# A change to a kernel

A Trainium2 kernel in raw Bass. Each change is traced through the code before it is run; then its result is given, and at the end why.

## The inputs

From the reference program:

~~~python
D_MODEL = 1024
BATCH = 1
SEQ = 256
DEPTH = 1
GDN_HEADS = 4
GDN_HEAD_DIM = 128
MLSTM_HEADS = 4
MLSTM_HEAD_DIM = 128
GDN_W = GDN_HEADS * GDN_HEAD_DIM
MLSTM_W = MLSTM_HEADS * MLSTM_HEAD_DIM
CONV_WIDTH = 4
GDN_CHUNK = 64
MLSTM_CHUNK = 64
PROJ_SIZES = (3 * GDN_W, GDN_W, GDN_HEADS, GDN_HEADS,
              2 * MLSTM_W, MLSTM_W, MLSTM_W, MLSTM_HEADS, MLSTM_HEADS)
PROJ_DIM = sum(PROJ_SIZES)
MEM_TOKENS = 256
XA_HEADS = 4
XA_HEAD_DIM = D_MODEL // XA_HEADS
PEER_HEADS = 8
PEER_N_KEYS = 128
PEER_N_EXPERTS = PEER_N_KEYS * PEER_N_KEYS
PEER_TOPK = 16
PEER_HALF = 128
PEER_QUERY_DIM = 2 * PEER_HALF
PEER_BLOCK = 128
NORM_EPS = 1e-6
DEPTH_2 = 2
N_A_LAYERS = DEPTH_2 // 2
N_B_LAYERS = DEPTH_2 - N_A_LAYERS
DN_ALPHA = (2.0 * DEPTH_2) ** 0.25
DN_BETA = (8.0 * DEPTH_2) ** -0.25
LN_EPS = 1e-5
FFN_DIM = int(math.ceil(8 * D_MODEL / 3 / 256)) * 256
SGU_HIDDEN = 4 * D_MODEL
SGU_HALF = SGU_HIDDEN // 2
SGU_GROUPS = 8
SGU_GROUP_DIM = SGU_HALF // SGU_GROUPS
def setup_inputs(seed=0):
    out = dict(first_inputs(seed))
    for name, value in second_inputs(seed + 1).items():
        if name != "x":
            out[name + "_2"] = value
    return out
def setup_inputs(seed=0):
    import zlib
    import numpy as np
    out = dict(_drawn_inputs(seed))
    spreads = {}
    factors = {'norm_mix_w': 5.847,
     'gdn_norm_w': 8.0,
     'mlstm_i_bias': 23.307,
     'mlstm_norm_w': 54.413,
     'norm_xa_w': 8.0,
     'norm_mem_w': 8.0,
     'norm_ffn_w': 64.0,
     'norm_final_w': 24.575,
     'rel_table_2': 3.962,
     'sgu_ln_g_2': 8.0,
     'sgu_ln_b_2': 51.489,
     'sgu_b_s_2': 4.709,
     'cmp_b1_2': 24.497}
    for name, (base, spread) in spreads.items():
        noise = np.random.default_rng([zlib.crc32(name.encode()), seed]).standard_normal(out[name].shape)
        drawn = base * np.exp(spread * noise) if base else spread * noise
        out[name] = jnp.asarray(drawn.astype(out[name].dtype))
    for name, factor in factors.items():
        out[name] = (out[name] * factor).astype(out[name].dtype)
    return out
~~~

## The kernel

This version passes the check below. Parts that the changes do not touch are left out, as marked.

~~~python
from contextlib import ExitStack, contextmanager
import numpy as np
import concourse.bass as bass
from concourse import mybir
F32 = mybir.dt.float32
U32 = mybir.dt.uint32
F32R = mybir.dt.float32r
ALU = mybir.AluOpType
ACT = mybir.ActivationFunctionType
AX_X = mybir.AxisListType.X
P = 128
D = 1024
SEQ = 256
TILES = SEQ // P
DC = D // P
COLS = 256
SLOT = DC * COLS
RING = 3
BUFFERS = 3
# ... lines 20 to 23 left out
HD = 128
CHUNK = 64
NCHUNK = SEQ // CHUNK
GW = HEADS * HD
PAIRS = HEADS * TILES
PEER_HEADS = 8
# ... lines 30 to 33 left out
SGU_HALF = 2048
# ... lines 35 to 63 left out
        ends = np.arange(NCMP)[None, :] * CMP_STRIDE + CMP_LEN - 1
# ... lines 65 to 79 left out
class Signals:
    def __init__(self, nc, ctx, size):
        self.pools = [[ctx.enter_context(nc.semaphore(f"stage_{'even' if n == 0 else 'odd'}_{m}"))
                       for m in range(size)] for n in range(2)]
        self.stage = 0
        self.taken = 0
    def new(self):
        self.taken += 1
        return self.pools[self.stage % 2][self.taken - 1]
    def next_stage(self):
        self.stage += 1
        self.taken = 0
# ... lines 92 to 95 left out
class Weights:
    def __init__(self, ring, loaded, used):
        self.ring, self.loaded, self.used = ring, loaded, used
        self.segments = []
        self.count = 0
        self.issued = 0
        self.taken = 0
        self.hold = 1 << 30
# ... lines 104 to 111 left out
    def slot(self, g):
        return self.ring[:, g % RING, :]
    def panel(self, g):
        return self.ring[:, g % RING, :].rearrange("p (c n) -> p c n", c=DC)
    def rows(self, g):
        return self.ring[:, g % RING, :].rearrange("p (r n) -> p r n", r=2)
    def _one(self, sp, g, source, unit, turn):
        r = g % RING
        if g >= RING:
            sp.wait_ge(self.used[r], turn)
        src = source(unit)
# ... lines 123 to 125 left out
        sp.dma_start(dst, src).then_inc(self.loaded[r], 16)
    def issue(self, sp, end):
        end = min(end, self.count)
        while self.issued < end:
            g = self.issued
            start, units, sources = [s for s in self.segments if s[0] <= g][-1]
            per = len(sources)
            body = RING // per
            u, k = divmod(g - start, per)
            last = min(start + units * per, end)
            turns = (last - g) // RING
            if k == 0 and per == RING and turns >= 3 and g >= RING:
                with sp.Fori(0, turns) as i:
                    for b in range(body):
                        for kk in range(per):
                            at = g + b * per + kk
                            self._one(sp, at, sources[kk], u + b + body * i, at // RING + i)
                self.issued += turns * RING
            else:
                self._one(sp, g, sources[k], u, g // RING)
                self.issued += 1
class Split:
    def __init__(self, k, ctx, name, shape):
        self.hi = k.sb(ctx, name + "_hi", shape, F32R)
        self.lo = k.sb(ctx, name + "_lo", shape, F32R)
    def at(self, *index):
        return self.hi[index], self.lo[index]
# ... lines 153 to 162 stand in the diff
            act.wait_ge(self.eaten, n - BUFFERS + 1 + per * i)
        for half in range(2):
# ... lines 165 to 174 stand in the diff
    def ready(self, pe, n, i=0, per=0):
        g = self.g0 + n
        pe.wait_ge(self.k.w.used[g % RING], g // RING + per // RING * i + 1)
    def panel(self, n):
        return [self.parts[:, n % BUFFERS, q, :].rearrange("p (c n) -> p c n", c=DC) for q in range(2)]
    def rows(self, n):
# ... lines 181 to 186 stand in the diff
    pe.matmul(out, lh, rl, start=False, stop=False)
    return pe.matmul(out, ll, rh, start=False, stop=stop)
def split_high(act, dst, src, scale=1.0):
    return act.activation(dst, src, ACT.Copy, scale=scale)
def split_low(dve, dst, src, hi, scale=1.0):
    return dve.scalar_tensor_tensor(dst, src, scale, hi.bitcast(F32), ALU.mult, ALU.subtract)
class Program:
# ... lines 194 to 199 stand in the diff
        used = [ctx.enter_context(nc.semaphore(f"slot_used_{r}")) for r in range(RING)]
        self.w = Weights(ring, loaded, used)
        self.x = self.sb(ctx, "x_natural", [P, TILES, D])
        self.xT = Split(self, ctx, "x_transposed", [P, DC, SEQ])
        self.ident = self.sb(ctx, "ident", [P, P])
        self.ones = self.sb(ctx, "ones", [P, P])
        self.cols = self.sb(ctx, "parameter_columns", [P, 120])
        self.eps = self.sb(ctx, "epsilons", [P, 2])
        self.stored = ctx.enter_context(nc.semaphore("output_stored"))
        self.expert_landed = [ctx.enter_context(nc.semaphore(f"expert_rows_landed_{n}")) for n in range(6)]
        self.bias_stored = ctx.enter_context(nc.semaphore("bias_rows_stored"))
        self.bias_spread = ctx.enter_context(nc.semaphore("bias_spread"))
        self.boot = ctx.enter_context(nc.semaphore("booted"))
        self.psum = ctx.enter_context(nc.psum_tensor("banks", [P, 8, 512], F32))
    def sb(self, ctx, name, shape, dt=F32):
        self.names[name] = self.names.get(name, 0) + 1
        if self.names[name] > 1:
            name = f"{name}_{self.names[name]}"
        return ctx.enter_context(self.nc.sbuf_tensor(name, shape, dt))
    def dump(self, name, src):
        if name in self.dumps:
            with self.stage() as block:
                done = self.sig.new()
# ... lines 223 to 238 left out
def use_slot(pe, k, g, turn=None):
    pe.wait_ge(k.w.loaded[g % RING], 16 * ((g // RING if turn is None else turn) + 1))
def used_slot(engine, k, g, turn=None):
    engine.wait_ge(k.w.used[g % RING], (g // RING if turn is None else turn) + 1)
# ... lines 243 to 253 left out
def load_parameters(k):
    a = k.a
    rows = [(a["norm_mix_w"][0], DC), (a["norm_xa_w"][0], DC), (a["norm_mem_w"][0], DC), (a["norm_ffn_w"][0], DC)]
    at = 0
    with ExitStack() as ctx, k.stage() as block:
# ... lines 259 to 268 left out
        def _(act):
            n = 0
            for v, chunks in rows:
# ... lines 272 to 281 left out
        def _(pe):
            pe.wait_ge(landed, 48)
            pe.wait_ge(rows_landed, 16 * (len(rows) + 9))
            pe.transpose(k.psum[:, 0, 0:116], raw[0:116, :], k.ident[0:116, 0:116]).then_inc(turned, 1)
        @block.vector
        def _(dve):
            dve.memset(k.eps[:, 0:1], EPS).then_inc(k.boot, 1)
            dve.memset(k.eps[:, 1:2], LN_EPS).then_inc(k.boot, 1)
            dve.wait_ge(turned, 1)
            dve.tensor_copy(k.cols[:, 0:116], k.psum[:, 0, 0:116]).then_inc(k.boot, 1)
        @block.gpsimd
# ... lines 293 to 300 stand in the diff
            ins.then_inc(ready, 1)
def norm_transpose(k, src, dst, col):
    with ExitStack() as ctx, k.stage() as block:
        xn = k.sb(ctx, "normed", [P, TILES, D])
        stat = k.sb(ctx, "row_stats", [P, 3, TILES])
        turned = k.sb(ctx, "normed_T", [P, 4, 4, P])
        squares, rooted, recip, normed, banks, weighted, high, written = (k.sig.new() for _ in range(8))
# ... lines 308 to 311 left out
        def _(act):
            for i in range(TILES):
                act.activation(xn[:, i, :], src[:, i, :], ACT.Square, accum_out=stat[:, 0, i:i + 1]).then_inc(squares, 1)
            act.wait_ge(squares, TILES)
            act.activation(stat[:, 1, :], stat[:, 0, :], ACT.Sqrt, bias=k.eps[:, 0:1], scale=1.0 / D).then_inc(rooted, 1)
            for b in range(4):
                act.wait_ge(weighted, b + 1)
                split_high(act, dst.hi[bank_part(b)], turned[:, b, :, :]).then_inc(high, 1)
        @block.vector
        def _(dve):
            dve.wait_ge(rooted, 1)
            dve.reciprocal(stat[:, 2, :], stat[:, 1, :]).then_inc(recip, 1)
            dve.wait_ge(recip, 1)
            for i in range(TILES):
                dve.tensor_scalar(xn[:, i, :], src[:, i, :], stat[:, 2, i:i + 1], None, ALU.mult).then_inc(normed, 1)
            def low(b):
                dve.wait_ge(high, b + 1)
                split_low(dve, dst.lo[bank_part(b)], turned[:, b, :, :], dst.hi[bank_part(b)]).then_inc(written, 1)
            for b in range(4):
                dve.wait_ge(banks, b + 1)
# ... lines 332 to 337 left out
        def _(pe):
            for i in range(TILES):
                pe.wait_ge(normed, i + 1)
# ... lines 341 to 346 left out
def split_turned(k, first, dst, banks, high, written):
    def highs(act):
        for b in range(4):
            act.wait_ge(banks, b + 1)
            split_high(act, dst.hi[bank_part(b)], bank4(k, first + b)).then_inc(high, 1)
    def lows(dve):
        for b in range(4):
            dve.wait_ge(high, b + 1)
            split_low(dve, dst.lo[bank_part(b)], bank4(k, first + b), dst.hi[bank_part(b)]).then_inc(written, 1)
    return highs, lows
def split_banks(k, first, dst, banks, high, written):
    def highs(act):
        for b in range(4):
            act.wait_ge(banks, b + 1)
            split_high(act, dst.hi[:, 2 * b:2 * b + 2, :], bank2(k, first + b)).then_inc(high, 1)
    def lows(dve):
        for b in range(4):
            dve.wait_ge(high, b + 1)
            split_low(dve, dst.lo[:, 2 * b:2 * b + 2, :], bank2(k, first + b), dst.hi[:, 2 * b:2 * b + 2, :]
                      ).then_inc(written, 1)
    return highs, lows
def transpose_natural(k, src, dst):
    with k.stage() as block:
        banks, high, written = (k.sig.new() for _ in range(3))
        highs, lows = split_turned(k, 0, dst, banks, high, written)
# ... lines 372 to 387 left out
def panels(k, items, small=None, along=None):
    g0 = k.w.take(len(items))
    by_act = [m for m, it in enumerate(items) if it[3] is not None or m % 2 == 1]
    by_dve = [m for m in range(len(items)) if m not in by_act]
    with ExitStack() as ctx, k.stage() as block:
# ... lines 393 to 434 left out
        def _(act):
# ... lines 436 to 442 left out
            if small:
                act.wait_ge(narrow_landed, 16 * len(views))
                split_high(act, narrows.hi[:, :, :], narrow[:, :, :]).then_inc(narrow_high, 1)
            for m in range(len(items)):
                if m + BUFFERS < len(items):
                    split.high(act, m + BUFFERS)
                if m in by_act:
                    func, scale = items[m][3], items[m][4]
                    split.finished(act, m)
                    act.activation(items[m][2], bank2(k, m % 6), func or ACT.Copy, scale=scale).then_inc(act_read, 1)
# ... lines 453 to 457 left out
            if small:
                act.wait_ge(narrow_done, 1)
                act.activation(small_dest, k.psum[:, 6, 0:TILES * width].rearrange("p (i n) -> p i n", i=TILES),
                               small_func or ACT.Copy).then_inc(act_read, 1)
        @block.vector
        def _(dve):
# ... lines 464 to 470 left out
            if small:
                dve.wait_ge(narrow_high, 1)
                split_low(dve, narrows.lo[:, :, :], narrow[:, :, :], narrows.hi[:, :, :]).then_inc(narrow_low, 1)
# ... lines 474 to 485 left out
def rows_product(k, aT, slots, finish):
    g0 = k.w.take(slots)
# ... lines 488 to 513 left out
def down(pe, k, aT, w, start, stop):
    for i in range(TILES):
        own = slice(i * P, (i + 1) * P)
        for half in range(2):
            cols = slice(half * 512, (half + 1) * 512)
# ... lines 519 to 532 left out
def copy_to(k, dst):
    def finish(ctx, block, done):
# ... lines 535 to 538 left out
        def take_act(act):
            done(act)
            act.activation(dst[:, 1, :], accumulated(k, 1), ACT.Copy).then_inc(copied, 1)
        return take_act, take_dve
    return finish
class Convolution:
    def __init__(self, k, padded, out, items):
        self.k, self.padded, self.out, self.items = k, padded, out, items
    def begin(self):
# ... lines 548 to 575 left out
def normalise_and_gate(k, s):
    with ExitStack() as ctx, k.stage() as block:
        sq = k.sb(ctx, "qk_squares", [P, 8, SEQ])
# ... lines 579 to 592 left out
        def _(pool):
            k.sig.clear_other(pool)
            pool.tensor_tensor(sq[:, 0:4, :], s.conv[:, 0:4, :], s.conv[:, 0:4, :], ALU.mult).then_inc(squared, 1)
            pool.tensor_scalar(s.conv[:, 16:20, :], s.conv[:, 16:20, :], HD ** -0.5, None, ALU.mult).then_inc(scaled, 1)
        @block.scalar
        def _(act):
            act.activation(sq[:, 4:8, :], s.conv[:, 4:8, :], ACT.Square).then_inc(squared, 1)
            for b in range(4):
                act.wait_ge(sums, b + 1)
                act.activation(root[:, 2 * b:2 * b + 2, :], bank2(k, b), ACT.Sqrt, bias=k.eps[:, 0:1]).then_inc(rooted, 1)
            act.wait_ge(gstep, 3)
            act.activation(g[:, 2, :, :], g[:, 1, :, :], ACT.Exp, scale=-1.0).then_inc(expd, 1)
            act.activation(row[:, 1, :], row[:, 1, :], ACT.Exp).then_inc(expd, 1)
            act.wait_ge(expd, 2)
            act.activation(g[:, 3, :, :], g[:, 2, :, :], ACT.Ln, bias=1.0).then_inc(logs, 1)
            act.activation(s.beta[:, :, :], s.gates[:, :, 4:8], ACT.Sigmoid).then_inc(logs, 1)
            for n in (1, 3, 5):
                act.wait_ge(turned, n + 1)
                b = [4, 5, 6, 7, 0, 1][n]
                act.activation(s.natural[:, 4 * n:4 * n + 4, :], k.psum[:, b, :].rearrange("p (a n) -> p a n", a=4),
                               ACT.Copy).then_inc(copied, 1)
        @block.tensor
        def _(pe):
            for b in range(4):
                pe.wait_ge(squared, 2)
                pe.matmul(k.psum[:, b, :], k.ones[:, :], sq[:, 2 * b:2 * b + 2, :], start=True, stop=True).then_inc(sums, 1)
# ... lines 619 to 633 left out
        def _(dve):
            dve.wait_ge(gates_landed, 64)
            dve.tensor_tensor(g[:, 0, :, 0:4], s.gates[:, :, 0:4], over_middle(row[:, 0, :], TILES), ALU.add).then_inc(gstep, 1)
            dve.scalar_tensor_tensor(g[:, 0, :, 4:8], s.gates[:, :, 12:16], -1.0, over_middle(row[:, 3, :], TILES),
                                     ALU.mult, ALU.subtract).then_inc(gstep, 1)
# ... lines 639 to 674 left out
def gdn_prepare(k, s):
    gc = s.run[:, 0, 0, :]
    with ExitStack() as ctx, k.stage() as block:
        def mats(name):
            return k.sb(ctx, name, [P, PAIRS, P])
        diag, low, up, rowexp, A, Y, W, X = (mats(n) for n in
# ... lines 681 to 833 left out
def mlstm_prepare(k, s):
    b, bl_own = s.run[:, 1, 0, :], s.run[:, 1, 1, :]
    bl_all = s.total[:, 1, :]
    with ExitStack() as ctx, k.stage() as block:
        def mats(name):
            return k.sb(ctx, name, [P, PAIRS, P])
        diag, work = mats("row_diagonal"), mats("row_work")
# ... lines 841 to 1008 left out
def mixer_output(k, s, mixed):
    with ExitStack() as ctx, k.stage() as block:
        gain = k.sb(ctx, "head_gains", [P, HD + GW])
        sq = k.sb(ctx, "output_squares", [P, 2 * PAIRS, HD])
# ... lines 1013 to 1057 left out
class MixerState:
    def __init__(self, k, ctx):
        def sb(name, shape):
            return k.sb(ctx, name, shape)
        self.consts = sb("constants_sb", [P, NCONST, P])
        self.conv = sb("convolved_T", [P, 20, SEQ])
        self.z = sb("gdn_z", [P, TILES, GW])
        self.mv = sb("mlstm_v", [P, TILES, GW])
        self.mo = sb("mlstm_o", [P, TILES, GW])
        self.gates = sb("gates", [P, TILES, 16])
        self.beta = sb("beta", [P, TILES, HEADS])
        self.log_i = sb("log_i", [P, TILES, HEADS])
        self.logs = sb("log_alpha_f", [P, TILES, 2, HEADS])
        self.run = sb("running_logs", [P, 2, 2, PAIRS])
        self.total = sb("chunk_totals", [P, 2, HEADS * NCHUNK])
        self.glast = sb("chunk_decays", [P, 2, HEADS * NCHUNK])
        self.emt = sb("exp_minus_m", [P, PAIRS])
# ... lines 1075 to 1113 left out
def attend_memory(k, qT, kT, v):
    DH = D // HEADS
    scale = DH ** -0.5
    with ExitStack() as ctx, k.stage() as block:
# ... lines 1118 to 1120 left out
        scored, maxed, negated, expd, recip, scaled, turned, copied, mixed, high, written = (k.sig.new() for _ in range(11))
        highs, lows = split_banks(k, 0, k.xT, mixed, high, written)
# ... lines 1123 to 1164 left out
        def _(act):
            for e in range(PAIRS):
                h, i = e // 2, e % 2
                act.wait_ge(negated, h + 1)
                act.activation(prob[:, e, :], k.psum[:, h, i * SEQ:(i + 1) * SEQ], ACT.Exp, bias=c[:, 1, e:e + 1],
                               scale=scale, accum_out=c[:, 2, e:e + 1]).then_inc(expd, 1)
# ... lines 1171 to 1191 left out
def pick_experts(k, picksT, iota):
    g0 = k.w.take(PEER_HEADS)
    with ExitStack() as ctx, k.stage() as block:
# ... lines 1195 to 1271 left out
        def _(act):
            def queries(m):
                split.finished(act, m)
                act.activation(qT[:, 2 * m:2 * m + 2, :], bank2(k, m % 4), ACT.Copy).then_inc(q_copied, 1)
            def scores(h):
# ... lines 1277 to 1279 left out
                act.activation(score[h % 2][:, :, :], k.psum[:, 4 + h % 2, :].rearrange("p (a n) -> p a n", a=4),
                               ACT.Copy).then_inc(score_copied, 1)
# ... lines 1282 to 1284 left out
            for b in range(4):
                act.wait_ge(keys_turned, b + 1)
                act.activation(keysT[:, 4 * b:4 * b + 4, :], k.psum[:, 4 + b, :].rearrange("p (a n) -> p a n", a=4),
                               ACT.Copy).then_inc(keys_copied, 1)
# ... lines 1289 to 1298 left out
            act.activation(picksT[:, 0:2, :], bank2(k, 6), ACT.Copy).then_inc(copied, 1)
# ... lines 1300 to 1308 left out
        def _(dve):
# ... lines 1310 to 1361 left out
            rows = best[:, :, :, :].rearrange("p i h n -> p (i h) n")
# ... lines 1363 to 1373 left out
def scatter_gates(k, picksT, iota, gates, loads):
    GROUP = 4
    BANKS = 4
    TURN = BANKS * GROUP
    with ExitStack() as ctx, k.stage() as block:
        rows = [k.sb(ctx, f"row_onehot_{b}", [P, GROUP, P]) for b in range(BANKS)]
        cols = [k.sb(ctx, f"column_onehot_{b}", [P, GROUP, P]) for b in range(BANKS)]
# ... lines 1381 to 1386 left out
        def hits(dve, t, b):
            for which, dst, count in ((0, rows[b], rows_hit), (1, cols[b], cols_ready)):
                dve.tensor_tensor(dst[:, :, :], over_middle(iota, GROUP),
                                  over_last(picksT[:, which, bass.ds(t, GROUP)], P), ALU.is_equal).then_inc(count, 1)
# ... lines 1391 to 1423 left out
        def _(act):
            with act.Fori(0, turns) as i:
                for b in range(BANKS):
                    act.wait_ge(made, BANKS * i + b + 1)
                    act.activation(gates[:, bass.ds(TURN * i + GROUP * b, GROUP), :],
                                   k.psum[:, b, :].rearrange("p (a n) -> p a n", a=GROUP), ACT.Copy).then_inc(emptied, 1)
class ExpertLoads:
    def __init__(self, k):
        self.k = k
        self.tables = [k.a[n][0].rearrange("(i j) d -> i j d", j=KEYS) for n in ("peer_u", "peer_v")]
        self.sixths = k.w.ring[:, :, :].rearrange("p r (f n) -> p (r f) n", f=2)
        self.u_turned = self.v_split = None
# ... lines 1436 to 1448 left out
def every_expert(k, gates, loads):
# ... lines 1450 to 1452 left out
    with ExitStack() as ctx, k.stage() as block:
# ... lines 1454 to 1517 left out
        def _(act):
            def u(m, i):
                if m >= 1:
                    act.wait_ge(products, m + TURN * i)
                for half in range(2):
                    src, c = u_half(m, half)
                    act.wait_ge(turned, 2 * m + half + 1 + 2 * TURN * i)
                    split_high(act, uT.hi[:, c, :], src).then_inc(u_high, 1)
# ... lines 1526 to 1555 left out
        def _(dve):
            def u(m, i):
                for half in range(2):
                    src, c = u_half(m, half)
                    dve.wait_ge(u_high, 2 * m + half + 1 + 2 * TURN * i)
                    split_low(dve, uT.lo[:, c, :], src, uT.hi[:, c, :]).then_inc(u_low, 1)
# ... lines 1562 to 1590 left out
def final_norm(k, rows):
    with ExitStack() as ctx, k.stage() as block:
        gain = k.sb(ctx, "final_gain", [P, D])
        sq = k.sb(ctx, "final_squares", [P, TILES, D])
        stat = k.sb(ctx, "final_stats", [P, 3, TILES])
        table = k.sb(ctx, "relative_table", [33, NH])
        onehot = k.sb(ctx, "bucket_onehot", [33, DISTS])
        landed, squares, rooted, vs, table_landed, future, made, copied = (k.sig.new() for _ in range(8))
        @block.sync
        def _(sp):
            sp.dma_start(gain[:, :], k.a["norm_final_w"].partition_broadcast(P)).then_inc(landed, 16)
# ... lines 1602 to 1610 left out
        def _(act):
            for i in range(TILES):
                act.activation(sq[:, i, :], k.x[:, i, :], ACT.Square, accum_out=stat[:, 0, i:i + 1]).then_inc(squares, 1)
            act.wait_ge(squares, TILES)
            act.activation(stat[:, 1, :], stat[:, 0, :], ACT.Sqrt, bias=k.eps[:, 0:1], scale=1.0 / D).then_inc(rooted, 1)
            act.wait_ge(made, 1)
            act.activation(rows[:, :], k.psum[0:NH, 0, :], ACT.Copy).then_inc(copied, 1)
        @block.vector
        def _(dve):
# ... lines 1620 to 1622 left out
            link(dve.reciprocal(stat[:, 2, :], stat[:, 1, :]))
            dve.wait_ge(landed, 16)
            for i in range(TILES):
                link(dve.scalar_tensor_tensor(k.x[:, i, :], k.x[:, i, :], stat[:, 2, i:i + 1], gain[:, :], ALU.mult, ALU.mult))
        k.idle_pool(block)
def load_gains(k, sp, gains, landed, which):
# ... lines 1629 to 1683 stand in the diff
    turns = (UNITS - 1) // TURN
    assert UNITS == 1 + TURN * turns and PER % RING == 0 and PER % BUFFERS == 0
    g0 = k.w.take(3 * UNITS)
    with ExitStack() as ctx, k.stage() as block:
        split = Splitter(k, ctx, g0)
        act_out = k.sb(ctx, "silu", [P, 2, 2, SEQ])
        hidden = Split(k, ctx, "hidden", [P, 2, 2, SEQ])
        gains_landed, silus, gated, highs, lows = (k.sig.new() for _ in range(5))
        def first(u, n):
            return n if u == 0 else 3 * u - 1 + n
        def last(u):
            return 3 * u + 4 if u < UNITS - 1 else 3 * UNITS - 1
        @block.sync
        def _(sp):
            load_gains(k, sp, gains, gains_landed, which)
            k.stream(sp)
            sp.wait_ge(gains_landed, 32)
        def up(pe, u, i):
            for n in range(2):
                if u >= 2:
                    pe.wait_ge((silus, gated)[n], u - 1 + TURN * i)
                split.ready(pe, first(u, n), i, PER)
                wh, wl = split.panel(first(u, n))
# ... lines 1707 to 1712 left out
        def down_unit(pe, u, i):
            split.ready(pe, last(u), i, PER)
            wh, wl = split.rows(last(u))
            pe.wait_ge(lows, u + 1 + TURN * i)
# ... lines 1717 to 1735 left out
        def _(act):
# ... lines 1737 to 1741 left out
            def high(u, i):
                act.wait_ge(gated, u + 1 + TURN * i)
                if u >= 2:
                    split.finished(act, last(u - 2), i, PER)
                split_high(act, hidden.hi[:, u % 2, :, :], act_out[:, u % 2, :, :]).then_inc(highs, 1)
# ... lines 1747 to 1759 left out
        def _(dve):
            def gate(u, i):
                split.finished(dve, first(u, 1), i, PER)
                dve.wait_ge(silus, u + 1 + TURN * i)
                if u >= 2:
                    dve.wait_ge(lows, u - 1 + TURN * i)
                out = act_out[:, u % 2, :, :]
                dve.scalar_tensor_tensor(out, out, 0.5, bank2(k, 5 + 2 * (u % 2)), ALU.mult, ALU.mult).then_inc(gated, 1)
            def low(u, i):
                dve.wait_ge(highs, u + 1 + TURN * i)
                split_low(dve, hidden.lo[:, u % 2, :, :], act_out[:, u % 2, :, :], hidden.hi[:, u % 2, :, :]).then_inc(lows, 1)
            def unit(u, i):
                split.low(dve, first(u, 0) + 1, i, PER)
                split.low(dve, first(u, 0) + 2, i, PER)
                split.low(dve, first(u, 0) + 3, i, PER)
                gate(u, i)
                low(u, i)
            split.low(dve, 0)
            split.low(dve, 1)
            split.low(dve, 2)
            gate(0, 0)
            low(0, 0)
            run(dve, unit)
        @block.gpsimd
        def _(pool):
            k.sig.clear_other(pool)
# ... lines 1786 to 1792 stand in the diff
        def take_act(act):
            load_gains(k, act, gains, landed, which)
            act.wait_ge(landed, 32)
        return take_act, (lambda dve: None)
    return finish
def spatial_gating(k, gains):
    with ExitStack() as ctx:
        mixedT = Split(k, ctx, "sgu_mixed_T", [P, 16, SEQ])
        with ExitStack() as inner:
            gatedT = k.sb(inner, "sgu_u_T", [P, 16, SEQ])
            v = k.sb(inner, "sgu_v", [P, TILES, SGU_HALF])
# ... lines 1804 to 1817 stand in the diff
        (self.landed, self.summed, self.negated, self.squared, self.rooted, self.recip, self.shift, self.scaled,
         self.gained, self.normed) = (self.k.sig.new() for _ in range(10))
    def load(self, sp):
        for n, name in enumerate(("sgu_ln_g_2", "sgu_ln_b_2")):
            sp.dma_start(self.gb[:, n, :], self.k.a[name][0].partition_broadcast(P)).then_inc(self.landed, 16)
    def dve(self, dve, m, result):
        v, stat, gb, step = self.v, self.stat, self.gb, m - self.first
        if step in (0, 1):
            i = step
            if i == 0:
                result(SGU_HALF // COLS - 1)
            dve.tensor_reduce(stat[:, 0, i:i + 1], v[:, i, :], AX_X, ALU.add).then_inc(self.summed, 1)
            dve.wait_ge(self.summed, i + 1)
            dve.tensor_scalar(stat[:, 1, i:i + 1], stat[:, 0, i:i + 1], -1.0 / SGU_HALF, None, ALU.mult
                              ).then_inc(self.negated, 1)
        if step == 3:
            dve.wait_ge(self.rooted, 1)
            dve.reciprocal(stat[:, 4, :], stat[:, 3, :]).then_inc(self.recip, 1)
            dve.wait_ge(self.recip, 1)
            dve.tensor_tensor(stat[:, 5, :], stat[:, 1, :], stat[:, 4, :], ALU.mult).then_inc(self.shift, 1)
        if step in (5, 6):
# ... lines 1839 to 1841 left out
            dve.tensor_tensor(v[:, i, :], v[:, i, :], gb[:, 0, :], ALU.mult).then_inc(self.gained, 1)
            dve.wait_ge(self.gained, i + 1)
            dve.tensor_tensor(v[:, i, :], v[:, i, :], gb[:, 1, :], ALU.add).then_inc(self.normed, 1)
    def act(self, act, m):
        v, stat, step = self.v, self.stat, m - self.first
        if step in (0, 1):
# ... lines 1848 to 1851 left out
            act.activation(self.sq[:, :], v[:, i, :], ACT.Square, bias=stat[:, 1, i:i + 1],
                           accum_out=stat[:, 2, i:i + 1]).then_inc(self.squared, 1)
        if step == 2:
            act.wait_ge(self.squared, 2)
            act.activation(stat[:, 3, :], stat[:, 2, :], ACT.Sqrt, bias=self.k.eps[:, 1:2],
                           scale=1.0 / SGU_HALF).then_inc(self.rooted, 1)
        if step in (4, 5):
            i = step - 4
# ... lines 1860 to 1872 stand in the diff
        def _(sp):
            sp.dma_start(ws[:, :, :], a["sgu_w_s_2"][0].rearrange("g t s -> t g s")).then_inc(ws_landed, 16)
            sp.dma_start(causal[:, :], a["constants"][:, C_CAUSAL_T * P:(C_CAUSAL_T + 1) * P]).then_inc(ws_landed, 16)
            sp.dma_start(bs[:, :, :].rearrange("p g t -> p (g t)"),
                         a["sgu_b_s_2"][0].rearrange("g t -> (g t)").partition_broadcast(P)).then_inc(ws_landed, 16)
            k.stream(sp)
# ... lines 1879 to 1894 left out
        def _(act):
            for g in range(SGU_GROUPS):
                act.wait_ge(gated, g + 1)
                split_high(act, mixedT.hi[:, 2 * g:2 * g + 2, :], gatedT[:, 2 * g:2 * g + 2, :]).then_inc(high, 1)
        @block.vector
        def _(dve):
            dve.wait_ge(ws_landed, 48)
            for b in range(2):
                dve.wait_ge(turned, b + 1)
                dve.tensor_tensor(wsT[:, 4 * b:4 * b + 4, :], k.psum[:, b, :].rearrange("p (a n) -> p a n", a=4),
                                  over_middle(causal[:, :], 4), ALU.mult).then_inc(masked, 1)
            def low_of(g):
# ... lines 1907 to 1913 stand in the diff
                dve.tensor_tensor(part, k.psum[:, g, :].rearrange("p (a n) -> p a n", a=4), over_middle(bs[:, g, :], 4),
                                  ALU.add).then_inc(biased, 1)
                dve.wait_ge(biased, g + 1)
                dst = gatedT[:, 2 * g:2 * g + 2, :]
                dve.tensor_tensor(dst, dst, part.rearrange("p (a b) n -> p a (b n)", a=2), ALU.mult).then_inc(gated, 1)
                if g >= 1:
# ... lines 1920 to 1922 left out
class SharedKV:
    def __init__(self, k, ctx):
        self.k_sel = k.sb(ctx, "k_sel_T", [P, KVG, SEQ])
        self.k_win = k.sb(ctx, "k_win_T", [P, KVG, SEQ])
        self.v_sel = k.sb(ctx, "v_sel", [P, TILES, KVG * HDIM])
        self.v_win = k.sb(ctx, "v_win", [P, TILES, KVG * HDIM])
        self.k_cmp = k.sb(ctx, "k_cmp_T", [P, KVG, 16])
        self.v_cmp = k.sb(ctx, "v_cmp", [16, KVG, HDIM])
        self.bias = k.sb(ctx, "position_bias", [P, NH, BIAS_W])
# ... lines 1932 to 1938 left out
def compress(k, s, raw):
    J = CMP_LEN // 2
    g0 = k.w.take(4)
    GN = KVG * NCMP
    with ExitStack() as ctx, k.stage() as block:
# ... lines 1944 to 1950 left out
        half = [slice(0, HDIM), slice(HDIM, P)]
        @block.sync
        def _(sp):
# ... lines 1954 to 1958 left out
            sp.dma_start(s.bias[:, :, :], view).then_inc(k.bias_spread, 16)
        @block.vector
        def _(dve):
# ... lines 1962 to 1975 left out
            for which, dst in ((2, s.k_sel), (3, s.k_win)):
                for g in range(KVG):
                    for h in range(2):
                        dve.tensor_copy(dst[half[h], g, :], raw[which][half[g % 2], g // 2, :]).then_inc(copied, 1)
# ... lines 1980 to 1987 left out
        def _(pe):
            pe.wait_ge(landed, 32)
            pe.transpose(k.psum[:, 7, 0:2 * J], pe_rows[:, :], k.ident[0:2 * J, 0:2 * J]).then_inc(pe_turned, 1)
            for n in range(2):
# ... lines 1992 to 1994 left out
                for c in range(2):
                    for j in range(J):
# ... lines 1997 to 1999 left out
                        if c == 1 and j % DC == DC - 1:
                            ins.then_inc(k.w.used[(g0 + 2 * n + j // DC) % RING], 1)
# ... lines 2002 to 2013 left out
        def _(act):
            for n in range(2):
                used_slot(act, k, g0 + 2 * n + 1)
                for c in range(2):
                    act.activation(hid[:, n, c, :], k.psum[:, 2 * n + c, 0:GN], ACT.Gelu,
                                   bias=k.cols[:, COL_B1 + 2 * n + c:COL_B1 + 2 * n + c + 1]).then_inc(gelud, 1)
# ... lines 2020 to 2030 left out
def attend(k, s, qT, gates):
    A, B = SEQ // 2, SEQ
    with ExitStack() as ctx, k.stage() as block:
        masks = k.sb(ctx, "cmp_masks", [P, 2, 16])
        first = [k.sb(ctx, f"scores_first_{b}", [P, 2, A]) for b in range(3)]
# ... lines 2036 to 2041 left out
        landed, scored, biased, negmax, expd, vs, weighed, turned, copied, outs, high, written = \
            (k.sig.new() for _ in range(12))
        def parts(h):
# ... lines 2045 to 2122 left out
        def head(dve, h, last):
# ... lines 2124 to 2146 left out
            dve.tensor_reduce(c[b][:, 0, 0, 1:3], first[b][:, :, :], AX_X, ALU.max, negate=True).then_inc(negmax, 1)
# ... lines 2148 to 2153 left out
        def _(dve):
            def output(j):
                dve.wait_ge(high, j + 1)
                split_low(dve, k.xT.lo[:, j, :], k.psum[:, 6 + j % 2, 0:SEQ], k.xT.hi[:, j, :]).then_inc(written, 1)
# ... lines 2158 to 2170 left out
        def _(act):
            def exps(h):
                b = h % 3
                for i, scored_of, done in ((1, second, 1), (0, first, 2)):
                    act.wait_ge(negmax, 3 * h + done)
                    for branch in range(2):
                        act.activation(scored_of[b][:, branch, :], scored_of[b][:, branch, :], ACT.Exp,
                                       bias=c[b][:, 0, i, branch + 1:branch + 2], accum_out=c[b][:, 1, i, branch + 1:branch + 2])
                act.wait_ge(negmax, 3 * h + 3)
                for i in range(TILES):
                    ins = act.activation(cs[b][:, i, 0:NCMP], cs[b][:, i, 0:NCMP], ACT.Exp, bias=c[b][:, 0, i, 0:1])
                ins.then_inc(expd, 1)
            def copy(h):
# ... lines 2184 to 2187 left out
                act.activation(pT[:, :, :, :].rearrange("p a i n -> p (a i n)"), k.psum[:, 4, :], ACT.Copy).then_inc(copied, 1)
                act.activation(flat(pT_last[:, :, :]), k.psum[:, 5, 0:B], ACT.Copy).then_inc(copied, 1)
                act.activation(cT[0:NCMP, :], k.psum[0:NCMP, 5, B:2 * B], ACT.Copy).then_inc(copied, 1)
            def output(j):
                act.wait_ge(outs, 2 * (j + 1))
                split_high(act, k.xT.hi[:, j, :], k.psum[:, 6 + j % 2, 0:SEQ]).then_inc(high, 1)
# ... lines 2194 to 2196 left out
                if n < NH:
                    exps(n)
                if n >= 5 and n % 2 == 1:
                    output((n - 5) // 2)
            output(NH // 2 - 1)
        k.idle_pool(block)
# ... lines 2203 to 2208 stand in the diff
        transpose_natural(k, k.x, k.xT)
        swiglu(k, gains, 0, rows)
        k.dump("h0", k.x)
        spatial_gating(k, gains)
        k.dump("h1", k.x)
        swiglu(k, gains, 2)
        k.dump("h2", k.x)
        s = SharedKV(k, ctx)
        shared_kv(k, s)
        swiglu(k, gains, 3)
# ... lines 2219 to 2225 stand in the diff
def row_slots(w, first=0):
    v = w.rearrange("(u r p) n -> u p r n", r=2, p=P)
    return lambda u: v[u, :, :, first:first + D]
def plan_weights(k):
    a, w = k.a, k.w
    w_in = a["w_in"][0]
    for first, n in ((0, 6), (1536, 2), (2056, 4), (3080, 2), (3592, 2)):
        w.add(n, column_panels(w_in, first))
# ... lines 2234 to 2236 left out
    w.add(4, row_slots(a["xa_wkv"][0], D))
    w.add(4, row_slots(a["xa_wo"][0]))
    w.add(8, column_panels(a["peer_wq"][0]))
    def ffn(layer, which):
        w2 = a["ffn_w2_2"][layer, which].rearrange("(u r p) n -> u p r n", r=2, p=P)
        w1, w3 = (column_panels(a[n][layer, which]) for n in ("ffn_w1_2", "ffn_w3_2"))
# ... lines 2243 to 2247 left out
    w.add(8, column_panels(a["sgu_w_in_2"][0], SGU_HALF))
# ... lines 2249 to 2254 left out
        w.add(2, lambda u, v=v: v[u])
# ... lines 2256 to 2304 left out
def store_output(k):
    with k.stage() as block:
        stored = k.stored
        @block.sync
        def _(sp):
            sp.dma_start(k.a["out"][0].rearrange("(i p) d -> p i d", p=P), k.x[:, :, :]).then_inc(stored, 16)
            sp.wait_ge(stored, 16)
        k.idle_pool(block)
def build(nc, a, until=99, dumps=None):
    with ExitStack() as ctx:
# ... lines 2315 to 2318 left out
        mixer(k)
        k.dump("x1", k.x)
        if until >= 2:
            cross_attention(k)
            k.dump("x2", k.x)
        if until >= 3:
# ... lines 2325 to 2331 stand in the diff
          "ln_g_2", "ln_b_2", "ffn_w1_2", "ffn_w3_2", "ffn_w2_2", "sgu_w_in_2", "sgu_ln_g_2", "sgu_ln_b_2",
          "sgu_w_s_2", "sgu_b_s_2", "sgu_w_out_2", "kv_w_2", "cmp_pe_2", "cmp_w1_2", "cmp_b1_2", "cmp_w2_2",
          "nsa_w_qg_2", "nsa_w_o_2"]
def kernel(**inputs):
    import concourse.bacc as bacc
    from concourse.bass_utils import run_bass_kernel_spmd
# ... lines 2338 to 2343 left out
    a["out"] = nc.dram_tensor("out_x", (1, SEQ, D), F32, kind="ExternalOutput").ap()
# ... lines 2345 to 2348 left out
~~~

## The check

Each version is built for the chip and then run in the instruction-level simulator with its race detector on. The run must end, and the outputs must be finite and agree with the reference within bounds. A version can fail by a data race, a semaphore race, a deadlock, NaN or inf, wrong values, a read of memory that it has not written, or a refusal by the build. The simulator fills memory that was never written with NaN and refuses most reads of bytes that still belong to an earlier tile. The race detector takes semaphore waits and drains, with what follows from them, as order. Queue order serves between TensorE's matmuls and transposes, except in the row-tile case below; on another engine it does not order a compute instruction's write after an earlier compute instruction's read, whatever the distance. It also counts as data races, when nothing orders them, two engines on one PSUM bank and 32-partition quadrant, reads included; two matmuls from different row tiles of one tiling mode into one bank and quadrant; and two Pool instructions in which different Q7 cores both read or both write the same 16 partitions, the cores being counted from each operand's start partition. A wait on an engine's compute instruction covers its earlier compute instructions. Most reads of SBUF or PSUM bytes last written under another tensor's name are refused, padding included.

## Change 1, to the kernel above

~~~diff
--- before.py
+++ after.py
@@ -153,10 +153,15 @@
 class Splitter:
     def __init__(self, k, ctx, g0):
         self.k, self.g0 = k, g0
-        self.parts = k.sb(ctx, "split_slots", [P, BUFFERS, 2, SLOT], F32R)
+        self.parts = k.split_parts
+        if self.parts is None:
+            self.parts = k.sb(ctx, "split_slots", [P, BUFFERS, 2, SLOT], F32R)
+        self.begun = 1 if k.begun == g0 else 0
         self.high_done = k.sig.new()
         self.eaten = k.sig.new()
     def high(self, act, n, i=0, per=0):
+        if n < self.begun:
+            return
         g, b = self.g0 + n, n % BUFFERS
         act.wait_ge(self.k.w.loaded[g % RING], 16 * (g // RING + per // RING * i + 1))
         if n >= BUFFERS:
@@ -165,10 +170,12 @@
             p = slice(half * SLOT // 2, (half + 1) * SLOT // 2)
             act.activation(self.parts[:, b, 0, p], self.k.w.slot(g)[:, p], ACT.Copy).then_inc(self.high_done, 1)
     def low(self, dve, n, i=0, per=0):
+        if n < self.begun:
+            return
         g, b = self.g0 + n, n % BUFFERS
         for half in range(2):
             p = slice(half * SLOT // 2, (half + 1) * SLOT // 2)
-            dve.wait_ge(self.high_done, 2 * n + half + 1 + 2 * per * i)
+            dve.wait_ge(self.high_done, 2 * (n - self.begun) + half + 1 + 2 * per * i)
             ins = dve.tensor_tensor(self.parts[:, b, 1, p], self.k.w.slot(g)[:, p], self.parts[:, b, 0, p].bitcast(F32),
                                     ALU.subtract)
         ins.then_inc(self.k.w.used[g % RING], 1)
@@ -181,6 +188,22 @@
         return [self.parts[:, n % BUFFERS, q, :].rearrange("p (r n) -> p r n", r=2) for q in range(2)]
     def finished(self, engine, n, i=0, per=0):
         engine.wait_ge(self.eaten, n + 1 + per * i)
+class Beginning:
+    def __init__(self, k):
+        self.k, self.g = k, k.w.taken
+        k.begun = self.g
+        self.high_done = k.sig.new()
+    def high(self, act, half):
+        k, p = self.k, slice(half * SLOT // 2, (half + 1) * SLOT // 2)
+        act.wait_ge(k.w.loaded[self.g % RING], 16 * (self.g // RING + 1))
+        act.activation(k.split_parts[:, 0, 0, p], k.w.slot(self.g)[:, p], ACT.Copy).then_inc(self.high_done, 1)
+    def low(self, dve, half):
+        k, p = self.k, slice(half * SLOT // 2, (half + 1) * SLOT // 2)
+        dve.wait_ge(self.high_done, half + 1)
+        ins = dve.tensor_tensor(k.split_parts[:, 0, 1, p], k.w.slot(self.g)[:, p], k.split_parts[:, 0, 0, p].bitcast(F32),
+                                ALU.subtract)
+        if half == 1:
+            ins.then_inc(k.w.used[self.g % RING], 1)
 def passes(pe, out, left, right, start, stop):
     (lh, ll), (rh, rl) = left, right
     pe.matmul(out, lh, rh, start=start, stop=False)
@@ -194,6 +217,8 @@
     def __init__(self, nc, ctx, a):
         self.nc, self.ctx, self.a = nc, ctx, a
         self.names = {}
+        self.split_parts = None
+        self.begun = None
         self.sig = Signals(nc, ctx, 36)
         ring = self.sb(ctx, "ring", [P, RING, SLOT])
         loaded = [ctx.enter_context(nc.semaphore(f"slot_loaded_{r}")) for r in range(RING)]
@@ -293,8 +318,10 @@
         def _(pool):
             k.sig.clear_other(pool)
 COL_MIX, COL_XA, COL_MEM, COL_FFN, COL_CONV, COL_B1 = 0, 8, 16, 24, 32, 112
-def turn_chunks(pe, k, src, tile, ready, first=0):
+def turn_chunks(pe, k, src, tile, ready, first=0, normed=None):
     for c in range(DC):
+        if normed is not None and c % 4 == 0:
+            pe.wait_ge(normed, 2 * tile + c // 4 + 1)
         ins = pe.transpose(k.psum[:, first + 2 * tile + c // 4, c % 4 * P:(c % 4 + 1) * P], src[:, c * P:(c + 1) * P],
                            k.ident[:, :])
         if c % 4 == 3:
@@ -1629,55 +1656,85 @@
     layer, n = divmod(which, 3)
     sp.dma_start(gains[:, 0, :], k.a["ln_g_2"][layer, n].partition_broadcast(P)).then_inc(landed, 16)
     sp.dma_start(gains[:, 1, :], k.a["ln_b_2"][layer, n].partition_broadcast(P)).then_inc(landed, 16)
-def post_norm(k, gains):
+def post_norm(k, gains, last=False):
     with ExitStack() as ctx, k.stage() as block:
         sq = k.sb(ctx, "centred_squares", [P, TILES, D])
-        stat = k.sb(ctx, "norm_stats", [P, 6, TILES])
+        stat = k.sb(ctx, "norm_stats", [P, 7, TILES])
         summed, negated, squared, rooted, recip, shift, scaled, gained, normed, banks, high, written = \
             (k.sig.new() for _ in range(12))
         highs, lows = split_turned(k, 4, k.xT, banks, high, written)
+        begin = None if last else Beginning(k)
+        halves = [slice(n * D // 2, (n + 1) * D // 2) for n in range(2)]
         @block.sync
         def _(sp):
             k.stream(sp)
+            if last:
+                for i in range(TILES):
+                    sp.wait_ge(normed, 2 * i + 2)
+                    sp.dma_start(k.a["out"][0][i * P:(i + 1) * P, :], k.x[:, i, :]).then_inc(k.stored, 16)
+                sp.wait_ge(k.stored, 16 * TILES)
         @block.vector
         def _(dve):
-            for i in range(TILES):
+            def mean(i):
                 dve.scalar_tensor_tensor(k.x[:, i, :], k.x[:, i, :], DN_ALPHA, accumulated(k, i), ALU.mult, ALU.add,
                                          accum_out=stat[:, 0, i:i + 1]).then_inc(summed, 1)
                 dve.wait_ge(summed, i + 1)
                 dve.tensor_scalar(stat[:, 1, i:i + 1], stat[:, 0, i:i + 1], -1.0 / D, None, ALU.mult).then_inc(negated, 1)
-            for i in range(TILES):
+            def scale(i):
                 dve.wait_ge(rooted, i + 1)
                 dve.reciprocal(stat[:, 4, i:i + 1], stat[:, 3, i:i + 1]).then_inc(recip, 1)
                 dve.wait_ge(recip, i + 1)
                 dve.tensor_tensor(stat[:, 5, i:i + 1], stat[:, 1, i:i + 1], stat[:, 4, i:i + 1], ALU.mult).then_inc(shift, 1)
-            for i in range(TILES):
+            def gain(i):
                 dve.wait_ge(scaled, i + 1)
                 dve.tensor_tensor(k.x[:, i, :], sq[:, i, :], gains[:, 0, :], ALU.mult).then_inc(gained, 1)
+            def bias(i):
                 dve.wait_ge(gained, i + 1)
-                dve.tensor_tensor(k.x[:, i, :], k.x[:, i, :], gains[:, 1, :], ALU.add).then_inc(normed, 1)
-            lows(dve)
+                for cols in halves:
+                    dve.tensor_tensor(k.x[:, i, cols], k.x[:, i, cols], gains[:, 1, cols], ALU.add).then_inc(normed, 1)
+            mean(0)
+            mean(1)
+            scale(0)
+            if begin:
+                begin.low(dve, 0)
+            gain(0)
+            scale(1)
+            bias(0)
+            gain(1)
+            bias(1)
+            if begin:
+                begin.low(dve, 1)
+                lows(dve)
         @block.scalar
         def _(act):
-            for i in range(TILES):
+            def squares(i):
                 act.wait_ge(negated, i + 1)
                 act.activation(sq[:, i, :], k.x[:, i, :], ACT.Square, bias=stat[:, 1, i:i + 1],
                                accum_out=stat[:, 2, i:i + 1]).then_inc(squared, 1)
                 act.wait_ge(squared, i + 1)
                 act.activation(stat[:, 3, i:i + 1], stat[:, 2, i:i + 1], ACT.Sqrt, bias=k.eps[:, 1:2],
                                scale=1.0 / D).then_inc(rooted, 1)
-            for i in range(TILES):
+            def scaling(i):
                 act.wait_ge(shift, i + 1)
                 act.activation(sq[:, i, :], k.x[:, i, :], ACT.Identity, bias=stat[:, 5, i:i + 1],
                                scale=stat[:, 4, i:i + 1]).then_inc(scaled, 1)
-            highs(act)
+            act.activation(stat[:, 6, 0:1], k.eps[:, 1:2], ACT.Sqrt)
+            if begin:
+                begin.high(act, 0)
+            squares(0)
+            scaling(0)
+            squares(1)
+            scaling(1)
+            if begin:
+                begin.high(act, 1)
+                highs(act)
         @block.tensor
         def _(pe):
-            for i in range(TILES):
-                pe.wait_ge(normed, i + 1)
-                turn_chunks(pe, k, k.x[:, i, :], i, banks, 4)
+            if not last:
+                for i in range(TILES):
+                    turn_chunks(pe, k, k.x[:, i, :], i, banks, 4, normed)
         k.idle_pool(block)
-def swiglu(k, gains, which, rows=None):
+def swiglu(k, gains, which, rows=None, final=False):
     UNITS = FFN_DIM // COLS
     TURN = 2
     PER = 3 * TURN
@@ -1786,7 +1843,7 @@
             if rows is not None:
                 pool.dma_start(k.a["bias_rows"].rearrange("p h x -> h p x"),
                                rows[:, :].unsqueeze(1).broadcast_to([NH, P, DISTS])).then_inc(k.bias_stored, 16)
-    post_norm(k, gains)
+    post_norm(k, gains, final)
 def gains_only(k, gains, which):
     def finish(ctx, block, done):
         landed = k.sig.new()
@@ -1804,14 +1861,14 @@
             gb = k.sb(inner, "sgu_gain_bias", [P, 2, SGU_HALF])
             panels(k, [("N", k.xT, v[:, :, n * COLS:(n + 1) * COLS], ACT.Gelu, 1.0) for n in range(8)]
                    + [("T", k.xT, gatedT[:, 2 * n:2 * n + 2, :], ACT.Gelu, 1.0) for n in range(8)],
-                   along=GateNorm(k, inner, v, gb))
-            mix_tokens(k, v, gatedT, mixedT)
+                   along=GateNorm(k, inner, v, gb, mixedT))
+            mix_tokens(k, v, gatedT, mixedT, gb)
         rows_product(k, mixedT, 8, gains_only(k, gains, 1))
     post_norm(k, gains)
 class GateNorm:
-    def __init__(self, k, ctx, v, gb):
+    def __init__(self, k, ctx, v, gb, unused):
         self.k, self.v, self.gb = k, v, gb
-        self.sq = k.sb(ctx, "sgu_centred_squares", [P, SGU_HALF])
+        self.sq = unused.hi[:, 0:SGU_HALF // SEQ, :].rearrange("p c t -> p (c t)")
         self.stat = k.sb(ctx, "sgu_stats", [P, 6, TILES])
         self.first = SGU_HALF // COLS + 1
     def begin(self):
@@ -1860,13 +1917,12 @@
             act.wait_ge(self.shift, 1)
             act.activation(v[:, i, :], v[:, i, :], ACT.Identity, bias=stat[:, 5, i:i + 1],
                            scale=stat[:, 4, i:i + 1]).then_inc(self.scaled, 1)
-def mix_tokens(k, v, gatedT, mixedT):
+def mix_tokens(k, v, gatedT, mixedT, scratch):
     with ExitStack() as ctx, k.stage() as block:
         ws = k.sb(ctx, "sgu_ws", [P, SGU_GROUPS, P])
         wsT = k.sb(ctx, "sgu_ws_T", [P, SGU_GROUPS, P])
         bs = k.sb(ctx, "sgu_bias", [P, SGU_GROUPS, P])
         causal = k.sb(ctx, "sgu_causal", [P, P])
-        sq = k.sb(ctx, "sgu_squares", [P, TILES, SGU_HALF])
         ws_landed, turned, masked, mixed, biased, gated, high, low = (k.sig.new() for _ in range(8))
         a = k.a
         @block.sync
@@ -1907,7 +1963,7 @@
                 dve.wait_ge(high, g + 1)
                 own = slice(2 * g, 2 * g + 2)
                 split_low(dve, mixedT.lo[:, own, :], gatedT[:, own, :], mixedT.hi[:, own, :]).then_inc(low, 1)
-            work = sq[:, :, :].rearrange("p i (c n) -> p (i c) n", n=P)
+            work = scratch[:, :, :].rearrange("p i (c n) -> p (i c) n", n=P)
             for g in range(SGU_GROUPS):
                 dve.wait_ge(mixed, g + 1)
                 part = work[:, 4 * g:4 * g + 4, :]
@@ -2203,6 +2259,7 @@
 def second_block(k):
     with ExitStack() as ctx:
         gains = k.sb(ctx, "norm_gain_bias", [P, 2, D])
+        k.split_parts = k.sb(ctx, "split_slots", [P, BUFFERS, 2, SLOT], F32R)
         rows = k.sb(ctx, "bias_by_distance", [NH, DISTS])
         final_norm(k, rows)
         k.dump("x3", k.x)
@@ -2219,7 +2276,7 @@
         k.dump("h3", k.x)
         sparse_attention(k, s, gains)
         k.dump("h4", k.x)
-        swiglu(k, gains, 5)
+        swiglu(k, gains, 5, final=True)
 def column_panels(w, first=0):
     v = w.rearrange("(c p) n -> p c n", p=P)
     return lambda u: v[:, :, bass.ds(first + COLS * u, COLS)]
@@ -2325,7 +2382,8 @@
             peer(k)
         if until >= 4:
             second_block(k)
-        store_output(k)
+        if until < 4:
+            store_output(k)
 _NAMES = ["x", "mem", "norm_mix_w", "w_in", "gdn_conv_w", "gdn_a_log", "gdn_dt_bias", "gdn_norm_w", "mlstm_conv_w",
           "mlstm_i_bias", "mlstm_f_bias", "mlstm_norm_w", "w_out", "norm_xa_w", "norm_mem_w", "xa_wq", "xa_wkv",
           "xa_wo", "norm_ffn_w", "peer_wq", "peer_sub_keys", "peer_u", "peer_v", "norm_final_w", "rel_table_2",
~~~

### Trace

**Step 1, the hunks in order.**
- `Splitter`: takes `k.split_parts` when it exists, sets `begun` to 0 or 1, skips panel 0 when begun, and shifts the `high_done` count.
- `Beginning`: new; splits ring slot `k.w.taken` into buffer 0 of `split_parts`, with one new signal and one `used` increment.
- `Program`: two fields start as None.
- `turn_chunks`: optional wait on `normed` per four chunks.
- `post_norm`: row 6 in `stat`, halves of `normed`, a new DVE and ACT order, an output DMA when `last`.
- `swiglu`: `final` is passed on.
- `spatial_gating`/`GateNorm`: `sq` becomes part of `mixedT.hi`.
- `mix_tokens`: scratch becomes `gb`, and its 16 KiB tensor goes.
- `second_block`: `split_slots` lives throughout; the last swiglu is final.
- `build`: `store_output` only below stage 4.

**Step 2, panel counts.** Does the shifted count match the increments? With `begun` = 1, panel 0 makes none in the new stage. Panel 1 makes 1 and 2; its low waits `2 * (1 - 1) + half + 1`, so 1 and 2. Panel 2 waits 3 and 4. In a swiglu loop, PER is 6, so trip i adds 12, which is what six panels of two halves add. `begun` is 0 elsewhere and the old formula returns. `eaten` is untouched: PE still eats panel 0, and panel 3 still waits `n - BUFFERS + 1` = 1 for buffer 0. The counts agree.

**Step 3, is the prepared panel the consumed one?** `Beginning` records `k.w.taken` before the next `take`, and the next taker gets that as g0. After swiglu 0 it is the SGU `panels` call, after the SGU it is swiglu 2. `rows_product` in the SGU takes later panels, so its g0 differs and `begun` is 0. The first taker inside `shared_kv` and `sparse_attention` is left out. In the first block `k.begun` is None, which equals no g0.

**Step 4, data of panel 0.** Each high half waits `loaded[g % RING]` at `16 * (g // RING + 1)`. Low half 0 waits `high_done` 1, half 1 waits 2, then increments `used[g % RING]` once. The consumer's `ready` waits `g // RING + 1`, which exactly this increment meets. It sits on the later DVE instruction, so it covers the first half too. Buffer 0 had PE readers in the preceding stage; the stage boundary separates them. Panel g+RING waits for the same `used` value before overwriting the slot. Could ACT wait for a load never issued? `k.stream(sp)` runs in this very stage with `taken` at g; its body is left out, but SP waits on nothing that ACT or DVE makes later here, as the uses of earlier panels are complete.

**Step 5, post_norm order.** A cycle between DVE and ACT is the suspicion. DVE runs mean 0, mean 1, scale 0, low half 0, gain 0, scale 1, bias 0, gain 1, bias 1, low half 1, lows. ACT runs the table warmer, high half 0, squares 0, scaling 0, squares 1, scaling 1, high half 1, highs.
- squares 0 needs negated 1 from mean 0, and gives rooted 1.
- scale 0 gives shift 1, so scaling 0 gives scaled 1, which gain 0 needs.
- squares 1 needs negated 2, already given; rooted 2 lets scale 1 give shift 2.
- scaling 1 gives scaled 2 for gain 1.
- high half 1 follows and gives the 2 that low half 1 needs.
Every wait looks back along one chain, so no cycle forms.

**Step 6, hazards in the same code.** `gain(0)` overwrites `k.x[:, 0, :]`, read by squares 0 and scaling 0; scaled 1 covers both ACT reads. scaling 0 overwrites `sq[:, 0, :]` after the Square there; `squared` 1 was waited. `bias(0)` waits gained 1 although scale 1 stands between; gain 1 raises it to 2 only after, and bias 1 waits 2. `stat[:, 1, i]` is read by scale after rooted, behind negated. The warmer reads `k.eps[:, 1:2]`, written at boot, and writes row 6, which has no other reader and lies inside the enlarged 7 rows.

**Step 7, transposes.** `normed` takes 1 and 2 for tile 0 and 3 and 4 for tile 1. PE waits `2 * tile + c // 4 + 1`: 1 at c=0, 2 at c=4, 3 and 4 for tile 1. Chunks 0 to 3 are columns 0 to 511, exactly half 0. Banks go 4, 5, 6, 7, with `ready` after each fourth chunk. ACT reads bank 4+b after `banks`, DVE after `high`; PE has moved to another bank. `accumulated` is read by both means before any `normed`, so even a shared bank would be ordered. Other callers pass no `normed`, so nothing changes for them.

**Step 8, last stage.** SP waits `normed` 2, stores rows 0 to 127, waits 4, stores 128 to 255, then waits `stored` 32. Both biases of a tile precede its store, and nothing writes `k.x` afterwards. The slice `i*P:(i+1)*P` maps to the same rows as the old `(i p)`. `begin` is None, so neither high, low, highs nor lows is issued, and PE issues no transposes; the waits on `banks` and `high` go with them. `store_output` is skipped, so `stored` starts from zero here.

**Step 9, borrowed scratch.** `unused.hi[:, 0:8, :]` flattens to 2048 F32R elements, the width of the Square output. Only the fp32 accumulator matters; the Trainium skill, in "ScalarE activation tables", has it add the fp32 results. Does something else use `mixedT.hi` in that stage? The panels write `v` and `gatedT` only. mix_tokens rewrites each `hi` pair for g 0 to 7 before `split_low` reads it, under the same tensor name. `gb` is [P, 2, 2048], viewed as 32 blocks of 128; g=7 takes 28 to 31. Its readers were steps 5 and 6 of GateNorm, m = 14 and 15, inside the panels stage. `part` is written, waited with `biased`, then read.

**Step 10, space.** The peak that can be formed is mix_tokens. Persistent: ring 24576, x 8192, xT 16384, ident and ones 1024, cols 480, eps 8, gains 8192, split 49152, rows about 2048 (512 columns, from the PSUM copy), giving 110056. Stage: mixedT 32768, `gatedT`, `v` and `gb` 49152, three of 4096, causal 512, giving 94720 beside the 48 of `sgu_stats`. The sum is 204776, against about 212992 usable by the skill's SBUF page. The panels stage loses the 8 KiB `sq`. `compress` and `attend` gain 48 KiB; their tensors are partly left out, and the printed ones are small.

**Step 11, weighing.** No fault was found. The riskiest new access is the next stage's PE read of buffer 0, split one stage earlier; `ins.then_inc(k.w.used[self.g % RING], 1)` after the wait on `high_done` closes it. What remains open is `stream`, the order inside `shared_kv`, and the unseen allocations in `attend`. The forecast is that the version will pass.

Verdict before the run: it passes the check (chance of passing: 86 in 100).

### Result

The version passed the check.

## Why change 1 passed

A near version failed with a semaphore race:

~~~text
SemaphoreRace: The program ends on core 0 but no engine of the core is ordered after these semaphore increments. Wait for each on core 0 before the program ends (a plain Pool drain also waits for Pool's own DMAs):
  semaphore $178 output_stored: SP (I-14875) (incremented it to 112), SP (I-14877) (incremented it to 128)
~~~

From that version to this one:

~~~diff
--- before.py
+++ after.py
@@ -1735,5 +1735,5 @@
                     turn_chunks(pe, k, k.x[:, i, :], i, banks, 4, normed)
         k.idle_pool(block)
-def swiglu(k, gains, which, rows=None, last=False):
+def swiglu(k, gains, which, rows=None, final=False):
     UNITS = FFN_DIM // COLS
     TURN = 2
@@ -1844,5 +1844,5 @@
                 pool.dma_start(k.a["bias_rows"].rearrange("p h x -> h p x"),
                                rows[:, :].unsqueeze(1).broadcast_to([NH, P, DISTS])).then_inc(k.bias_stored, 16)
-    post_norm(k, gains, last)
+    post_norm(k, gains, final)
 def gains_only(k, gains, which):
     def finish(ctx, block, done):
@@ -2277,5 +2277,5 @@
         sparse_attention(k, s, gains)
         k.dump("h4", k.x)
-        swiglu(k, gains, 5, last=True)
+        swiglu(k, gains, 5, final=True)
 def column_panels(w, first=0):
     v = w.rearrange("(c p) n -> p c n", p=P)
~~~

The easiest place to break is the name of the flag. `swiglu` defines an inner `def last(u):`, so a parameter called `last` is rebound to a function, which is always truthy. The near version ended in `post_norm(k, gains, last)`, so every `swiglu` would take the `last` branch.

The message fits. The printed calls are 0, 2, 3 and 5. Each adds two increments of 16 to `k.stored`, 32 per call and 128 in all. The last call raises it to 112 and 128, the two increments named. Its `sp.wait_ge(k.stored, 16 * TILES)` asks for 32, already reached in the first call, so nothing waits for the final stores. The rule comes from the message: each DMA's semaphore increment must be ordered before the program ends.

Here `final` collides with nothing. `post_norm(k, gains, final)` gets False three times and True only from `swiglu(k, gains, 5, final=True)`. The spatial-gating call uses `last=False`. `k.stored` starts that stage at 0, ends at 32, and the wait for 32 covers both DMAs.

The near version would also have skipped `highs`, `lows` and the transposes after the earlier calls. Whether its values were then wrong is not shown: the message reports only the semaphore race.

On a chip. No chip run of this version is shown, and a pass in the simulator leaves that open.

The trace in hindsight. Step 8 decided it, with 16 * 2 = 32 increments and a wait for 32. Its reason, "`store_output` is skipped, so `stored` starts from zero here", does not carry it: `store_output` comes after `second_block` in `build`, and what is needed is `last` to be false in every earlier call, of which step 1 only notes that "`final` is passed on" and "the last swiglu is final". The inner `def last(u):` was never examined. The 204776 bytes (without the 48 of `sgu_stats`), the `high_done` counts and m = 14 and 15 recount correctly. Steps 3, 4 and 10 rested on left-out lines: the takers in `shared_kv` and `sparse_attention`, `stream`, and the tensors of `attend`. The pass settles these for the build and simulator only.

To carry over. When a flag is added to a function that defines helpers inside, check that no inner `def` rebinds the flag's name before it is passed on. For a cumulative DMA semaphore, count the increments of all calls against the final wait.
